# A change to a kernel

A Trainium2 kernel in Tile for eight cores. Each change is traced through the code before it is run; then its result is given, and at the end why.

## The inputs

From the reference program:

~~~python
D_MODEL = 1024
BATCH = 1
SEQ = 256
DEPTH = 2
HEAD_DIM = 64
N_HEADS_A = D_MODEL // (2 * HEAD_DIM)
N_HEADS_B = D_MODEL // (2 * HEAD_DIM)
N_KV_B = max(1, N_HEADS_B // 4)
GROUP_B = N_HEADS_B // N_KV_B
MIX_WIDTH = (N_HEADS_A + N_HEADS_B) * HEAD_DIM
DILATED_CONFIGS = ((128, 1), (512, 4), (2048, 16))
SWA_RADIUS = 128
N_BUCKETS = 32
MAX_DISTANCE = 1024
D_FF = ((8 * D_MODEL // 3 + 127) // 128) * 128
PLE_DIM = 256
EPS = 1e-6
QBLOCK = 128
NEG = -1e30
QKV_WIDTHS = (N_HEADS_A * HEAD_DIM, N_HEADS_A * HEAD_DIM, N_HEADS_A * HEAD_DIM,
              N_HEADS_B * HEAD_DIM, N_KV_B * HEAD_DIM, N_KV_B * HEAD_DIM)
QKV_WIDTH = sum(QKV_WIDTHS)
kernel_name = "hybrid_dilated_swa_macaron_encoder"
_drawn_inputs = setup_float32
def setup_float32(seed: int = 0) -> dict:
    key = jax.random.key(0)
    ks = jax.random.split(key, 20)
    f32 = jnp.float32
    def nrm(k, shape):
        return jax.random.normal(k, shape, f32)
    def w(k, shape, fan_in):
        return nrm(k, shape) * fan_in ** -0.5
    def gain(k, shape):
        return 1.0 + 0.05 * nrm(k, shape)
    return {
        "x": nrm(ks[0], (BATCH, SEQ, D_MODEL)),
        "p": nrm(ks[1], (DEPTH, BATCH, SEQ, PLE_DIM)),
        "rel_bias": 0.5 * nrm(ks[2], (N_BUCKETS, N_HEADS_A + N_HEADS_B)),
        "norm_ffn1": gain(ks[3], (DEPTH, D_MODEL)),
        "ffn1_w_in": w(ks[4], (DEPTH, D_MODEL, 2 * D_FF), D_MODEL),
        "ffn1_w_out": w(ks[5], (DEPTH, D_FF, D_MODEL), D_FF),
        "norm_mix": gain(ks[6], (DEPTH, D_MODEL)),
        "w_qkv": w(ks[7], (DEPTH, D_MODEL, QKV_WIDTH), D_MODEL),
        "q_norm_a": gain(ks[8], (DEPTH, HEAD_DIM)),
        "k_norm_a": gain(ks[9], (DEPTH, HEAD_DIM)),
        "q_norm_b": gain(ks[10], (DEPTH, HEAD_DIM)),
        "k_norm_b": gain(ks[11], (DEPTH, HEAD_DIM)),
        "sink_b": 0.5 * nrm(ks[12], (DEPTH, N_HEADS_B)),
        "w_o": w(ks[13], (DEPTH, MIX_WIDTH, D_MODEL), MIX_WIDTH),
        "norm_ffn2": gain(ks[14], (DEPTH, D_MODEL)),
        "ffn2_w_in": w(ks[15], (DEPTH, D_MODEL, 2 * D_FF), D_MODEL),
        "ffn2_w_out": w(ks[16], (DEPTH, D_FF, D_MODEL), D_FF),
        "norm_ple": gain(ks[17], (DEPTH, D_MODEL)),
        "w_ple_gate": w(ks[18], (DEPTH, D_MODEL, D_MODEL), D_MODEL),
        "w_ple_proj": w(ks[19], (DEPTH, PLE_DIM, D_MODEL), PLE_DIM),
    }
def setup_float32(seed=0):
    import zlib
    import numpy as np
    out = dict(_drawn_inputs(seed))
    spreads = {}
    factors = {'norm_mix': 3.77,
     'q_norm_a': 8.0,
     'k_norm_a': 8.0,
     'q_norm_b': 8.0,
     'k_norm_b': 8.0,
     'sink_b': 8.0,
     'norm_ple': 4.935}
    for name, (base, spread) in spreads.items():
        noise = np.random.default_rng([zlib.crc32(name.encode()), seed]).standard_normal(out[name].shape)
        drawn = base * np.exp(spread * noise) if base else spread * noise
        out[name] = __import__('jax').numpy.asarray(drawn.astype(out[name].dtype))
    for name, factor in factors.items():
        out[name] = (out[name] * factor).astype(out[name].dtype)
    return out
def setup_inputs():
    return {k: jnp.asarray(v).astype(jnp.bfloat16) for k, v in setup_float32(0).items()}
~~~

## The kernel

This version passes the check below.

~~~python
import math
import numpy as np
import concourse.bass as bass
import concourse.tile as tile
from concourse import mybir
F = mybir.ActivationFunctionType
A = mybir.AluOpType
AX = mybir.AxisListType
BF = mybir.dt.bfloat16
F32 = mybir.dt.float32
F16 = mybir.dt.float16
I32 = mybir.dt.int32
U16 = mybir.dt.uint16
P = 128
EPS = 1e-6
NEG = -1e30
LW = 136
WARM = 256
FF = 352
GROUPS = [list(range(8))]
ALL = ("core_a", "core_b", "hbm")
def input_shard_spec():
    return {
        "ffn1_w_out": (None, ALL, None),
        "ffn2_w_out": (None, ALL, None),
        "w_o": (None, None, ALL),
        "w_ple_gate": (None, None, ALL),
        "w_ple_proj": (None, None, ALL),
    }
def _buckets():
    rel = np.arange(512) - 255
    n = np.abs(rel)
    nf = np.maximum(n, 1).astype(np.float32)
    large = 8 + (np.log(nf / np.float32(8)) / np.float32(math.log(128.0)) * np.float32(8)).astype(np.int32)
    large = np.minimum(large, 15)
    b = np.where(rel > 0, 16, 0) + np.where(n < 8, n, large)
    one = np.zeros((32, 512), np.float32)
    one[b, np.arange(512)] = 1.0
    return one
def _masks():
    i = np.arange(256)[:, None]
    j = np.arange(256)[None, :]
    d = np.abs(i - j)
    n = (d <= 64).astype(np.int32) + ((i - j) % 4 == 0) + ((i - j) % 16 == 0)
    a = np.where(n > 0, np.log(np.maximum(n, 1).astype(np.float64)), NEG)
    b = np.where(d <= 128, 0.0, NEG)
    m = np.stack([a, b], axis=1).astype(np.float32)
    return np.ascontiguousarray(m.reshape(2, 128, 2, 256).transpose(1, 0, 2, 3))
def kernel(tc, ins, outs):
    import contextlib
    import ml_dtypes
    nc = tc.nc
    V, S, T, G, SP = nc.vector, nc.scalar, nc.tensor, nc.gpsimd, nc.sync
    spid = SP.partition_id()
    vpid = V.partition_id()
    bf16 = ml_dtypes.bfloat16
    with contextlib.ExitStack() as es:
        cp = es.enter_context(tc.sbuf_pool(name="const", bufs=1))
        wp = es.enter_context(tc.sbuf_pool(name="weights", bufs=1))
        tp = es.enter_context(tc.sbuf_pool(name="temps", bufs=2))
        ps_gu = es.enter_context(tc.psum_pool(name="ps_gu", bufs=3))
        ps_fo = es.enter_context(tc.psum_pool(name="ps_fo", bufs=2))
        ps_idle = es.enter_context(tc.psum_pool(name="ps_idle", bufs=1))
        ps_sm = es.enter_context(tc.psum_pool(name="ps_sm", bufs=2))
        KINDS = ["a1", "hi", "lo", "ao", "x2", "a2", "xp", "xo"]
        every = {}
        for l in range(2):
            for kd in KINDS:
                dt = {"lo": U16}.get(kd, F16)
                if l == 1 and kd == "xo":
                    dt = BF
                for h in range(2):
                    every[l, kd, h] = cp.tile([P, 8, LW if kd == "lo" else P], dt, name=f"every_{kd}{l}{h}")
        slots = {key: i for i, key in enumerate(every)}
        cc = es.enter_context(
            tc.collective(replica_groups=GROUPS, shared_outs=[e[:] for e in every.values()], sems=len(every))
        )
        PACE = {
            (0, "a1", 0): 0, (0, "a1", 1): 0, (0, "mix", 0): 0, (0, "mix", 1): 19, (0, "ao", 0): 0, (0, "ao", 1): 0,
            (0, "x2", 0): 0, (0, "x2", 1): 11, (0, "a2", 0): 0, (0, "a2", 1): 0,
            (0, "xo", 0): 0, (0, "xo", 1): 6, (1, "a1", 0): 0, (1, "a1", 1): 0, (1, "mix", 0): 0, (1, "mix", 1): 17,
            (1, "ao", 0): 0, (1, "ao", 1): 0, (1, "a2", 0): 0, (1, "a2", 1): 0,
        }
        WARMUP = {
            "start": 11, "x": 3, "a1": (2, 2), "sto": 4, "mix": 1, "scores": 2, "soft": 12, "pa": 2,
            "pt": 2, "po": 3, "ao": (2, 1), "x2": 6, "a2": (2, 5), "xp": 4, "gt": 3, "xo": (2, 8),
        }
        def exchange(key, src, **pattern):
            dst, sem = every[key], cc.sems[slots[key]]
            inc = cc.remote_dma_broadcast_einops(dst[:], src[:], remote_sem=sem, **pattern)
            cc.wait_inc(sem, inc, acquire=[dst[:]])
            return dst
        def gather(l, kd, h, msg):
            return exchange((l, kd, h), msg, repeat="R p f -> S p R f")
        def alltoall(l, kd, h, src):
            return exchange((l, kd, h), src, rearrange="R p S f -> S p R f")
        es.enter_context(tc.manual_schedule())
        pending = []
        SYNC = mybir.DependencyInfo(mybir.DependencyClass.Sync, mybir.DependencyReason.DATA)
        def later(out, src):
            pending.append((out, src))
        def pace(n, after=None):
            for _ in range(min(n, len(pending))):
                out, src = pending.pop(0)
                d = SP.dma_start(out=out, in_=src)
                if after is not None:
                    tc.add_manual_dep(d.ins, after.ins.name, SYNC, reason="pace the loads")
        W = {}
        def load_in(l, f):
            w = W["in", l, f] = wp.tile([P, 8, 2 * FF], BF, name=f"win{l}{f}", tag="win", bufs=3)
            src = ins[f"ffn{f}_w_in"][l].rearrange("(k p) c -> p k c", p=P)
            for g in range(2):
                for k in range(0, 8, 2):
                    later(
                        w[:, k : k + 2, g * FF : (g + 1) * FF],
                        src[:, k : k + 2, bass.ds(spid * FF + g * 2816, FF)],
                    )
        def load_out(l, f):
            w = W["out", l, f] = wp.tile([P, 3, 1024], BF, name=f"wout{l}{f}", tag="wout", bufs=3)
            src = ins[f"ffn{f}_w_out"][l]
            for k in range(3):
                n = min(P, FF - k * P)
                later(w[0:n, k, :], src[k * P : k * P + n, :])
        def load_qkv(l):
            w = W["qkv", l] = wp.tile([P, 8, 384], BF, name=f"wqkv{l}")
            src = ins["w_qkv"][l].rearrange("(k p) c -> p k c", p=P)
            kv = spid // 4
            for j, at in enumerate(
                [spid * 64 + 512, kv * 64 + 2048, spid * 64, spid * 64 + 1536, spid * 64 + 1024, kv * 64 + 2176]
            ):
                later(w[:, :, j * 64 : (j + 1) * 64], src[:, :, bass.ds(at, 64)])
        def load_o(l):
            w = W["o", l] = wp.tile([P, 8, P], BF, name=f"wo{l}")
            for a in range(2):
                later(
                    w[64 * a : 64 * (a + 1), :, :],
                    ins["w_o"][l, 512 * a : 512 * (a + 1)].rearrange("(k p) c -> p k c", p=64),
                )
        def load_gate(l):
            w = W["gate", l] = wp.tile([P, 8, P], BF, name=f"wgate{l}")
            src = ins["w_ple_gate"][l].rearrange("(k p) c -> p k c", p=P)
            for k in range(0, 8, 4):
                later(w[:, k : k + 4, :], src[:, k : k + 4, :])
        def load_pp(l):
            later(pr[:, l], ins["p"][l, 0].rearrange("(t p) c -> p t c", p=P))
            later(wproj[:, l], ins["w_ple_proj"][l].rearrange("(k p) c -> p k c", p=P))
        onehot_d = nc.inline_tensor(_buckets().astype(bf16), name="onehot_const")
        mask_d = nc.inline_tensor(_masks(), name="mask_const")
        ident_d = nc.inline_tensor(np.eye(128, dtype=np.float32).astype(bf16), name="ident_const")
        identf_d = nc.inline_tensor(np.eye(128, dtype=np.float32), name="identf_const")
        ident = cp.tile([P, P], BF, name="ident")
        nrm = cp.tile([48, P], BF, name="nrm")
        nrm1 = cp.tile([16, P], BF, name="nrm1")
        rel = cp.tile([32, 16], BF, name="rel")
        onehot = cp.tile([32, 512], BF, name="onehot")
        qg = cp.tile([P, 2], BF, name="qg")
        kg = cp.tile([P, 2], BF, name="kg")
        snk = cp.tile([P, 16], BF, name="snk")
        identf = cp.tile([P, P], F32, name="identf")
        pr = cp.tile([P, 2, 2, 256], BF, name="pr")
        wproj = cp.tile([P, 2, 2, P], BF, name="wproj")
        bias = cp.tile([P, 2, 2, 256], F32, name="bias")
        def load_norm(eng, out, key):
            eng.dma_start(out=out, in_=ins[key][:, :].rearrange("l (k p) -> (l k) p", p=P))
        xr = cp.tile([P, 2, 1024], BF, name="xr")
        SP.dma_start(out=xr[:, 0, :], in_=ins["x"][0, 0:P, :])
        S.dma_start(out=ident[:], in_=ident_d[:, :])
        load_norm(S, nrm1[:], "norm_ffn1")
        load_in(0, 1)
        pace(4)
        SP.dma_start(out=xr[:, 1, :], in_=ins["x"][0, P : 2 * P, :])
        pace(4)
        load_out(0, 1)
        pace(3)
        for n, key in enumerate(["norm_mix", "norm_ffn2", "norm_ple"]):
            load_norm(SP, nrm[16 * n : 16 * (n + 1), :], key)
        SP.dma_start(out=rel[:], in_=ins["rel_bias"][:, :])
        SP.dma_start(out=onehot[:], in_=onehot_d[:, :])
        load_qkv(0)
        pace(len(pending))
        SP.dma_start(out=identf[:], in_=identf_d[:, :])
        for t, nm in ((qg, "q_norm"), (kg, "k_norm")):
            for a, s in enumerate("ab"):
                SP.dma_start(out=t[64 * a : 64 * (a + 1), :], in_=ins[f"{nm}_{s}"][:, :].rearrange("l e -> e l"))
        SP.dma_start(out=snk[:], in_=ins["sink_b"][:, :].flatten().unsqueeze(0).broadcast_to([P, 16]))
        for t in range(2):
            later(bias[:, t], mask_d[:, t])
        load_o(0)
        load_pp(0)
        load_in(0, 2)
        load_out(0, 2)
        load_gate(0)
        load_in(1, 1)
        load_out(1, 1)
        load_qkv(1)
        load_o(1)
        load_pp(1)
        load_in(1, 2)
        load_out(1, 2)
        load_gate(1)
        ones = cp.tile([P, 1], BF, name="ones")
        V.memset(ones[:], 1.0)
        idle = cp.tile([P, P + WARM], BF, name="idle")
        V.memset(idle[:], 0.0)
        idle_ps = ps_idle.tile([P, WARM], F32, name="idle_ps")
        def tr_tile(n, dtype, pool=ps_sm, tag="sm"):
            t = pool.tile([P, n], dtype, name="tr", tag=tag)
            return t[:]
        def warm(n):
            for _ in range(n):
                T.matmul(idle_ps[:], lhsT=idle[:, 0:P], rhs=idle[:, P:], start=True, stop=True)
        mhalf = cp.tile([P, 4], F32, name="mhalf")
        V.memset(mhalf[:], -0.5)
        qT = cp.tile([P, 2, 2, P], F32, name="qT")
        G.memset(qT[:], 0.0)
        kT = cp.tile([P, 2, P], F32, name="kT")
        ident16 = cp.tile([P, P], F16, name="ident16")
        V.tensor_copy(ident16[:], ident[:])
        warm(WARMUP["start"])
        gains = cp.tile([P, 64], F32, name="gains")
        def load_gains(src, n):
            gps = tr_tile(16 * n, BF)
            T.transpose(gps, src[:], ident[0 : 16 * n, 0 : 16 * n])
            V.tensor_copy(gains[:, 64 - 16 * n :] if n > 1 else gains[:, 0:16], gps)
        mygain = cp.tile([P, 2], F32, name="mygain")
        units = []
        def prescale_later(w, n, l, c0, c1):
            for k in range(8):
                units.append((w, k, 16 * n + 8 * l + k, c0, c1))
        def prescale(n, eng=V):
            for _ in range(min(n, len(units))):
                w, k, c, c0, c1 = units.pop(0)
                out, in_, g = w[:, k, c0:c1].bitcast(F16), w[:, k, c0:c1], gains[:, c : c + 1]
                if eng is V:
                    V.tensor_scalar(out, in_, g, None, op0=A.mult)
                else:
                    S.activation(out, in_, F.Copy, scale=g)
        resid = [tp.tile([P, P], F32, name="resid", bufs=4) for h in range(2)]
        xT = [cp.tile([P, 8, P], F16, name=f"xT{h}") for h in range(2)]
        def load_x(h):
            for q in range(2):
                xps = ps_fo.tile([P, 4, P], BF, name="xps", tag="fo")
                for k in range(4):
                    c = 4 * q + k
                    T.transpose(xps[:, k, :], xr[:, h, c * P : (c + 1) * P], ident[:])
                for k in range(4):
                    c = 4 * q + k
                    if q:
                        S.activation(xT[h][:, c, :], xps[:, k, :], F.Copy, scale=gains[:, c : c + 1])
                    else:
                        V.tensor_scalar(xT[h][:, c, :], xps[:, k, :], gains[:, c : c + 1], None, op0=A.mult)
        def x_squares(h):
            st = cp.tile([P, 1], F32, name=f"stx{h}")
            junk = tp.tile([P, 1024], BF, name="junk", bufs=1)
            S.activation(junk[:], xr[:, h, :], F.Square, accum_out=st[:])
            return st
        own = [cp.tile([P, P], BF, name=f"own{h}") for h in range(2)]
        def own_x(h):
            V.tensor_copy(own[h][:], xr[:, h, bass.ds(vpid * P, P)])
        def own_xT(h):
            ops = tr_tile(P, BF)
            T.transpose(ops, own[h][:], ident[:])
            V.tensor_copy(resid[h][:], ops)
        def squares(xT):
            sq = tp.tile([P, 8, P], BF, name="sq")
            V.tensor_tensor(sq[:], xT[:], xT[:], op=A.mult)
            return sq
        def row_sums(sq):
            st = ps_sm.tile([P, 1], F32, name="st", tag="sm")
            for k in range(8):
                T.matmul(st[:], lhsT=sq[:, k, :], rhs=ones[:], start=(k == 0), stop=(k == 7))
            return st
        def half_rstd(st):
            v4 = tp.tile([P, 1], F32, name="v4")
            V.tensor_scalar(v4[:], st[:], 4.0 / 1024, 4 * EPS, op0=A.mult, op1=A.add)
            rh = tp.tile([P, 1], F32, name="rh")
            G.tensor_tensor(rh[:], v4[:], mhalf[:, 0:1], op=A.pow)
            return v4, rh
        acts = [cp.tile([P, 3 * P], F16, name=f"act{i}") for i in range(2)]
        for t in acts:
            G.memset(t[:, FF:], 0.0)
        class FfnIn:
            def __init__(self, l, f, xT, st=None):
                self.w, self.xT, self.st = W["in", l, f], xT, st
                self.scaled = st is None
                self.sq = squares(xT) if self.scaled else None
            def mm(self, c, o, ks):
                for k in ks:
                    rhs = self.w[:, k, c * FF : (c + 1) * FF]
                    T.matmul(
                        o[:], lhsT=self.xT[:, k, :], rhs=rhs.bitcast(F16) if self.scaled else rhs,
                        start=(k == 0), stop=(k == 7),
                    )
            def gate(self):
                self.g = ps_gu.tile([P, FF], F32, name="g", tag="gu")
                self.mm(0, self.g, range(6))
                if self.scaled:
                    self.st = row_sums(self.sq)
                self.mm(0, self.g, range(6, 8))
            def rstd(self):
                v4, self.rh = half_rstd(self.st)
                self.rq = tp.tile([P, 1], F32, name="rq")
                V.reciprocal(self.rq[:], v4[:])
            def gate_act(self):
                th = tp.tile([P, FF], F32, name="th")
                S.activation(th[:], self.g[:], F.Tanh, scale=self.rh[:])
                self.a = tp.tile([P, FF], F32, name="a")
                V.scalar_tensor_tensor(self.a[:], th[:], 1.0, self.g[:], op0=A.add, op1=A.mult)
            def up(self):
                self.u = ps_gu.tile([P, FF], F32, name="u", tag="gu")
                self.mm(1, self.u, range(8))
            def up_act(self):
                self.act = acts.pop(0)
                acts.append(self.act)
                V.scalar_tensor_tensor(self.act[:, 0:FF], self.a[:], self.rq[:], self.u[:], op0=A.mult, op1=A.mult)
            def transposed(self):
                tps = tr_tile(3 * P, F16).rearrange("p (k r) -> p k r", k=3)
                for k in range(3):
                    T.transpose(tps[:, k, :], self.act[:, k * P : (k + 1) * P], ident16[:])
                self.actT = tp.tile([P, 3, P], F16, name="actT")
                V.tensor_copy(self.actT[:], tps)
        def ffn(l, f, xs):
            fa, fb = [FfnIn(l, f, xs[h]) for h in range(2)]
            fa.gate()
            fa.rstd()
            fa.gate_act()
            fa.up()
            fa.up_act()
            fb.gate()
            fb.rstd()
            fa.transposed()
            fb.gate_act()
            fb.up()
            fb.up_act()
            return [ffn_part(l, f, 0, fa, fb.transposed), ffn_part(l, f, 1, fb)]
        def ffn_part(l, f, h, half, between=None):
            kd = f"a{f}"
            part, last = ffn_out(l, f, half, between)
            out = alltoall(l, kd, h, part)
            pace(PACE[l, kd, h], last)
            return out
        def ffn_out(l, f, half, between=None):
            wo = W["out", l, f]
            part = tp.tile([P, 8, P], F16, name="part")
            for q in range(2):
                fo = ps_fo.tile([P, 4, P], F32, name="fo", tag="fo")
                for m in range(4):
                    c = (4 * q + m) * P
                    for k in range(3):
                        n = min(P, FF - k * P)
                        T.matmul(
                            fo[:, m, :], lhsT=wo[0:n, k, c : c + P], rhs=half.actT[0:n, k, :], start=(k == 0), stop=(k == 2)
                        )
                if q == 0:
                    V.tensor_copy(part[:, 0:4, :], fo[:])
                    if between:
                        between()
                else:
                    last = S.copy(part[:, 4:8, :], fo[:])
            return part, last
        def summed(parts):
            s = ps_sm.tile([P, P], F32, name="s", tag="sm")
            for r in range(8):
                T.matmul(s[:], lhsT=ident16[:], rhs=parts[:, r, :], start=(r == 0), stop=(r == 7))
            return s
        def new_resid(h, delta):
            new = tp.tile([P, P], F32, name="resid", bufs=4)
            V.tensor_tensor(new[:], delta[:], resid[h][:], op=A.add)
            resid[h] = new
            return new
        def update(l, kd, h, delta):
            msg = tp.tile([P, P], F16, name="msg", bufs=4)
            last = V.tensor_tensor(msg[:], delta[:], resid[h][:], op=A.add)
            out = gather(l, kd, h, msg)
            new_resid(h, delta)
            pace(PACE.get((l, kd, h), 0), last)
            return out
        def update_mix(l, h, delta):
            new = new_resid(h, delta)
            g = mygain[:, l : l + 1]
            sq = tp.tile([P, P], BF, name="sqo")
            S.activation(sq[:], new[:], F.Square)
            hi = tp.tile([P, P], F16, name="hi")
            V.tensor_scalar(hi[:], new[:], g, None, op0=A.mult)
            xh = gather(l, "hi", h, hi)
            lo = tp.tile([P, LW], U16, name="lo")
            nc.vector.memset(lo[:, P + 2 : LW], 0)
            V.scalar_tensor_tensor(lo[:, 0:P].bitcast(BF), new[:], g, hi[:], op0=A.mult, op1=A.subtract)
            warm(WARMUP["sto"])
            st = ps_sm.tile([P, 1], F32, name="sto", tag="sm")
            T.matmul(st[:], lhsT=sq[:], rhs=ones[:], start=True, stop=True)
            last = S.copy(lo[:, P : P + 2].bitcast(F32), st[:])
            xl = gather(l, "lo", h, lo)
            pace(PACE[l, "mix", h], last)
            return xh, xl
        def qk_mm(l, xs, c0, c1, pool, tag):
            xh, xl = xs
            w = W["qkv", l]
            o = pool.tile([P, c1 - c0], F32, name="o", tag=tag)
            for k in range(8):
                T.matmul(o[:], lhsT=xh[:, k, :], rhs=w[:, k, c0:c1], start=(k == 0), stop=False)
            for k in range(8):
                T.matmul(o[:], lhsT=xl[:, k, 0:P].bitcast(BF), rhs=w[:, k, c0:c1], start=False, stop=(k == 7))
            return o
        def v_mm(l, xs):
            o = ps_gu.tile([P, 2, P], F32, name="ov", tag="gu")
            for h in range(2):
                for k in range(8):
                    T.matmul(
                        o[:, h, :], lhsT=xs[h][0][:, k, :], rhs=W["qkv", l][:, k, 256:384], start=(k == 0), stop=(k == 7)
                    )
            return o
        def mix_rstd(xl):
            st = tp.tile([P, 1], F32, name="stm")
            V.tensor_reduce(st[:], xl[:, :, P : P + 2].bitcast(F32).rearrange("p r o -> p o r"), axis=AX.X, op=A.add)
            vx = tp.tile([P, 1], F32, name="vx")
            V.tensor_scalar(vx[:], st[:], 1.0 / 1024, EPS, op0=A.mult, op1=A.add)
            ve = tp.tile([P, 1], F32, name="ve")
            V.tensor_scalar(ve[:], vx[:], EPS, None, op0=A.mult)
            rx = tp.tile([P, 1], F32, name="rx")
            G.tensor_tensor(rx[:], vx[:], mhalf[:, 0:1], op=A.pow)
            return ve, rx
        def head_squares(o, n):
            sq = tp.tile([P, n, 64], F32, name=f"sq{n}")
            S.activation(sq[:], o[:, 0 : 64 * n], F.Square)
            return sq
        def head_rstd(sq, n, ve):
            ss = tp.tile([P, n], F32, name=f"ss{n}")
            V.tensor_reduce(ss[:], sq[:], axis=AX.X, op=A.add)
            v5 = tp.tile([P, n], F32, name=f"vh{n}")
            V.tensor_scalar(v5[:], ss[:], 1.0 / 64, ve[:], op0=A.mult, op1=A.add)
            rs = tp.tile([P, n], F32, name=f"rs{n}")
            G.tensor_tensor(rs[:], v5[:], mhalf[:, 0:n], op=A.pow)
            return rs
        def head_scale(o, n, rs):
            qk = tp.tile([P, n, 64], F32, name=f"qk{n}")
            V.tensor_tensor(
                qk[:],
                o[:, 0 : 64 * n].rearrange("p (a e) -> p a e", a=n),
                rs[:].unsqueeze(2).broadcast_to([P, n, 64]),
                op=A.mult,
            )
            return qk
        def k_transpose(l, h, k):
            tk = tr_tile(P, F32, ps_fo, "fo") if h else tr_tile(P, F32)
            T.transpose(tk, k, identf[:])
            V.tensor_scalar(kT[:, h, :], tk, kgf[:, l : l + 1], None, op0=A.mult)
        def q_transpose(l, h, q):
            tq = tr_tile(P, F32, ps_fo, "fo") if h else tr_tile(P, F32)
            T.transpose(tq, q, identf[:])
            for a in range(2):
                r = slice(64 * a, 64 * (a + 1))
                S.activation(qT[r, h, a, :], tq[r, :], F.Copy, scale=qgf[r, l : l + 1])
        def scores(h):
            s = ps_gu.tile([P, 2, 256], F32, name="s", tag="gu")
            for a in range(2):
                T.matmul(s[:, a, :], lhsT=qT[:, h, a, :], rhs=kT[:], start=True, stop=True)
            return s
        def softmax(l, h, s):
            lg, m = lgs[h], tp.tile([P, 2], F32, name="m")
            p = tp.tile([P, 2, 257], F16, name="p")
            den = tp.tile([P, 2], F32, name="den")
            for a in range(2):
                V.tensor_tensor_reduce(
                    out=lg[:, a, 0:256], in0=s[:, a, :], in1=bias[:, h, a, :], scale=-1.0,
                    scalar=snkf[:, l : l + 1] if a else -NEG,
                    op0=A.add, op1=A.min, accum_out=m[:, a : a + 1],
                )
                S.activation(
                    p[:, a, 0 : 256 + a], lg[:, a, 0 : 256 + a], F.Exp, bias=m[:, a : a + 1], scale=-1.0,
                    accum_out=den[:, a : a + 1],
                )
            return p, den
        def normalize(p, den):
            rd = tp.tile([P, 2], F32, name="rd")
            V.reciprocal(rd[:], den[:])
            dg = tp.tile([P, 2, P], F16, name="dg")
            for a in range(2):
                V.tensor_scalar(dg[:, a, :], ident16[:], rd[:, a : a + 1], None, op0=A.mult)
            return dg
        def attend_transpose(p, dg):
            pT = tp.tile([P, 2, 2, P], F16, name="pT")
            for kt in range(2):
                pool, tag = (ps_gu, "gu") if kt else (ps_fo, "fo")
                tps = pool.tile([P, 2, P], F32, name="pt", tag=tag)
                for a in range(2):
                    T.matmul(
                        tps[:, a, :], lhsT=p[:, a, kt * P : (kt + 1) * P], rhs=dg[:, a, :], start=True, stop=True
                    )
                if kt:
                    V.tensor_copy(pT[:, kt], tps[:])
                else:
                    S.copy(pT[:, kt], tps[:])
            return pT
        def attend(l, h, pT):
            o = ps_sm.tile([P, P], F32, name="oT", tag="sm")
            for a in range(2):
                c = slice(64 * a, 64 * (a + 1))
                for kt in range(2):
                    T.matmul(o[c, :], lhsT=vv[:, kt, c], rhs=pT[:, kt, a, :], start=(kt == 0), stop=(kt == 1))
            msg = tp.tile([P, P], F16, name="msg", bufs=4)
            last = V.tensor_copy(msg[:], o[:])
            out = gather(l, "ao", h, msg)
            pace(PACE[l, "ao", h], last)
            return out
        def proj(l, oT):
            w = W["o", l]
            s = ps_sm.tile([P, P], F32, name="wo", tag="sm")
            for r in range(8):
                T.matmul(s[:], lhsT=w[:, r, :], rhs=oT[:, r, :], start=(r == 0), stop=(r == 7))
            return s
        def ple_gate(l, xT):
            w = W["gate", l]
            gram = ps_sm.tile([P, P], F32, name="gram", tag="sm")
            for k in range(8):
                T.matmul(gram[:], lhsT=xT[:, k, :], rhs=xT[:, k, :], start=(k == 0), stop=(k == 7))
            junk = tp.tile([P, P], BF, name="gramd", bufs=1)
            v4 = tp.tile([P, 1], F32, name="v4")
            V.tensor_tensor_reduce(
                out=junk[:], in0=gram[:], in1=ident[:], scale=4.0 / 1024, scalar=4 * EPS, op0=A.mult, op1=A.add,
                accum_out=v4[:],
            )
            rh = tp.tile([P, 1], F32, name="rh")
            G.tensor_tensor(rh[:], v4[:], mhalf[:, 0:1], op=A.pow)
            gt = ps_gu.tile([P, P], F32, name="gt", tag="gu")
            for k in range(8):
                T.matmul(gt[:], lhsT=xT[:, k, :], rhs=w[:, k, :].bitcast(F16), start=(k == 0), stop=(k == 7))
            th = tp.tile([P, P], F32, name="pth")
            S.activation(th[:], gt[:], F.Tanh, scale=rh[:])
            return th
        qgf = cp.tile([P, 2], F32, name="qgf")
        kgf = cp.tile([P, 2], F32, name="kgf")
        snkf = cp.tile([P, 2], F32, name="snkf")
        lgs = [cp.tile([P, 2, 257], F32, name=f"lg{h}") for h in range(2)]
        pph = [[cp.tile([P, P], F32, name=f"pph{l}{h}") for h in range(2)] for l in range(2)]
        tbs = []
        tabs = [cp.tile([32, P], BF, name=f"tab{a}") for a in range(2)]
        def make_tabs():
            for a in range(2):
                V.tensor_copy(tabs[a][:], rel[:, bass.ds(vpid + 8 * a, 1)].broadcast_to([32, P]))
        def make_tables():
            scr = nc.dram_tensor("bias_scratch", [2, P, 512], BF)
            for a in range(2):
                gp = ps_gu.tile([P, 512], F32, name="gp", tag="gu")
                T.matmul(gp[:], lhsT=tabs[a][:], rhs=onehot[:], start=True, stop=True)
                gs = xr[:, a, 0:512]
                S.copy(gs, gp[:])
                SP.dma_start(out=scr[a], in_=gs)
            for a in range(2):
                tb = tp.tile([P, 2, 256], BF, name="tb")
                for t in range(2):
                    src = scr[a]
                    skew = bass.AP(src.tensor, a * P * 512 + 255 - 128 * t, [[511, P], [1, 256]])
                    SP.dma_start(out=tb[:, t, :], in_=skew)
                tbs.append(tb)
        def make_gains():
            V.tensor_scalar(qgf[:], qg[:], 0.125, None, op0=A.mult)
            V.tensor_copy(kgf[:], kg[:])
            for l in range(2):
                V.tensor_scalar(snkf[:, l : l + 1], snk[:, bass.ds(vpid + 8 * l, 1)], -1.0, None, op0=A.mult)
        def make_bias():
            for a in range(2):
                (V if a else G).tensor_tensor(bias[:, :, a, :], bias[:, :, a, :], tbs[a][:], op=A.add)
        def transpose_p(l):
            pT = tp.tile([P, 2, 256], BF, name="plT", bufs=1)
            tps = tr_tile(512, BF).rearrange("p (k r) -> p k r", k=2)
            for k in range(2):
                for t in range(2):
                    T.transpose(tps[:, k, t * P : (t + 1) * P], pr[:, l, t, k * P : (k + 1) * P], ident[:])
            S.copy(pT[:], tps)
            return pT
        def project_p(l, pT):
            for t in range(2):
                o = ps_sm.tile([P, P], F32, name="ppo", tag="sm")
                for k in range(2):
                    T.matmul(
                        o[:], lhsT=pT[:, k, t * P : (t + 1) * P], rhs=wproj[:, l, k, :], start=(k == 0), stop=(k == 1)
                    )
                V.tensor_scalar(pph[l][t][:], o[:], 0.5, None, op0=A.mult)
        H = range(2)
        cur = xT
        for l in range(2):
            vv = cp.tile([P, 2, P], F16, name=f"vv{l}")
            if l == 0:
                load_gains(nrm1, 1)
                sts = [x_squares(0)]
                load_x(0)
                own_x(0)
                warm(WARMUP["x"])
                fa = FfnIn(0, 1, xT[0], sts[0])
                fa.gate()
                fa.rstd()
                fa.gate_act()
                load_x(1)
                own_x(1)
                sts.append(x_squares(1))
                fa.up()
                fa.up_act()
                fb = FfnIn(0, 1, xT[1], sts[1])
                fb.gate()
                fb.rstd()
                fa.transposed()
                fb.gate_act()
                fb.up()
                fb.up_act()
                parts = [ffn_part(0, 1, 0, fa, fb.transposed)]
                for h in H:
                    own_xT(h)
                load_gains(nrm, 3)
                for i in range(2):
                    V.tensor_copy(mygain[:, i : i + 1], gains[:, bass.ds(vpid + 16 + 8 * i, 1)])
                make_tabs()
                parts.append(ffn_part(0, 1, 1, fb))
                make_tables()
            else:
                parts = ffn(l, 1, cur)
            xs = []
            for h in H:
                warm(WARMUP["a1"][h])
                xs.append(update_mix(l, h, summed(parts[h])))
            warm(WARMUP["mix"])
            if l == 0:
                make_gains()
            oa = qk_mm(l, xs[0], 0, 256, ps_gu, "gu")
            obk = qk_mm(l, xs[1], 0, 128, ps_fo, "fo")
            obq = qk_mm(l, xs[1], 128, 256, ps_gu, "gu")
            ov = v_mm(l, xs)
            vea, rxa = mix_rstd(xs[0][1])
            veb, rxb = mix_rstd(xs[1][1])
            rsa = head_rstd(head_squares(oa, 4), 4, vea)
            rsk = head_rstd(head_squares(obk, 2), 2, veb)
            rsq = head_rstd(head_squares(obq, 2), 2, veb)
            qka = head_scale(oa, 4, rsa)
            kb = head_scale(obk, 2, rsk)
            k_transpose(l, 0, qka[:, 0:2, :])
            q_transpose(l, 0, qka[:, 2:4, :])
            k_transpose(l, 1, kb[:])
            qb = head_scale(obq, 2, rsq)
            q_transpose(l, 1, qb[:])
            S.activation(vv[:, 0, :], ov[:, 0, :], F.Copy, scale=rxa[:])
            S.activation(vv[:, 1, :], ov[:, 1, :], F.Copy, scale=rxb[:])
            if l == 0:
                make_bias()
            for g in range(2):
                prescale_later(W["in", l, 2], 2, l, g * FF, (g + 1) * FF)
            warm(WARMUP["scores"])
            sc = [scores(0)]
            sc.append(scores(1))
            for h in H:
                V.tensor_copy(lgs[h][:, 1, 256:257], snkf[:, l : l + 1])
            prescale(5)
            sm = [softmax(l, h, sc[h]) for h in H]
            warm(WARMUP["soft"])
            dg = [normalize(*sm[h]) for h in H]
            pT = [attend_transpose(sm[0][0], dg[0])]
            warm(WARMUP["pa"])
            pT.append(attend_transpose(sm[1][0], dg[1]))
            warm(WARMUP["pt"])
            oT = [attend(l, h, pT[h]) for h in H]
            plT = transpose_p(l)
            prescale(4)
            warm(WARMUP["po"])
            project_p(l, plT)
            prescale(4, S)
            last_units = units[:]
            units.clear()
            prescale_later(W["gate", l], 3, l, 0, P)
            prescale(8, S)
            cur = []
            for h in H:
                warm(WARMUP["ao"][h])
                cur.append(update(l, "x2", h, proj(l, oT[h])))
            warm(WARMUP["x2"])
            units.extend(last_units)
            prescale(len(units))
            parts = ffn(l, 2, cur)
            if l == 0:
                prescale_later(W["in", 1, 1], 0, 1, 0, 2 * FF)
                prescale(3)
            prescale(min(4, len(units)), S)
            cur = []
            for h in H:
                warm(WARMUP["a2"][h])
                cur.append(update(l, "xp", h, summed(parts[h])))
            warm(WARMUP["xp"])
            if l == 0:
                prescale(len(units))
                ths = [ple_gate(l, cur[h]) for h in H]
                warm(WARMUP["gt"])
                cur = []
                for h in H:
                    dl = tp.tile([P, P], F16, name="dl")
                    V.scalar_tensor_tensor(dl[:], ths[h][:], 1.0, pph[l][h][:], op0=A.add, op1=A.mult)
                    dT = ps_sm.tile([P, P], F32, name="dT", tag="sm")
                    T.matmul(dT[:], lhsT=dl[:], rhs=ident16[:], start=True, stop=True)
                    warm(WARMUP["xo"][h])
                    cur.append(update(l, "xo", h, dT))
            else:
                base, ths = [], []
                for h in H:
                    ths.append(ple_gate(l, cur[h]))
                    xrow = tr_tile(P, F32)
                    T.transpose(xrow, resid[h][:], identf[:])
                    b = tp.tile([P, P], F32, name="base")
                    V.tensor_tensor(b[:], xrow, pph[l][h][:], op=A.add)
                    base.append(b)
                for h in H:
                    dl = tp.tile([P, P], F32, name="dlf")
                    V.tensor_tensor(dl[:], ths[h][:], pph[l][h][:], op=A.mult)
                    msg = tp.tile([P, P], BF, name="msgo")
                    V.tensor_tensor(msg[:], dl[:], base[h][:], op=A.add)
                    full = gather(l, "xo", h, msg)
                    SP.dma_start(
                        out=outs[0][0, h * P : (h + 1) * P, :], in_=full[:].rearrange("p r f -> p (r f)")
                    )
        assert not pending and not units
~~~

## The check

Each version is built for the chip and then run in the instruction-level simulator with its race detector on. The run must end, and the outputs must be finite and agree with the reference within bounds. A version can fail by a data race, a semaphore race, a deadlock, NaN or inf, wrong values, a read of memory that it has not written, or a refusal by the build. The simulator fills memory that was never written with NaN and refuses most reads of bytes that still belong to an earlier tile. Tile gives a tile its slot at its first write; tiles of one tag take their slots in the order in which the code first writes them, while other ready work may be reordered; a deadlock over slots is found when the kernel is built.

## Change 1, to the kernel above

~~~diff
--- before.py
+++ after.py
@@ -82,7 +82,7 @@
             (1, "ao", 0): 0, (1, "ao", 1): 0, (1, "a2", 0): 0, (1, "a2", 1): 0,
         }
         WARMUP = {
-            "start": 11, "x": 3, "a1": (2, 2), "sto": 4, "mix": 1, "scores": 2, "soft": 12, "pa": 2,
+            "start": 11, "x": 3, "a1": (2, 2), "sto": 4, "mix": 1, "scores": 2, "soft": 9, "pa": 1,
             "pt": 2, "po": 3, "ao": (2, 1), "x2": 6, "a2": (2, 5), "xp": 4, "gt": 3, "xo": (2, 8),
         }
         def exchange(key, src, **pattern):
@@ -211,8 +211,7 @@
                 T.matmul(idle_ps[:], lhsT=idle[:, 0:P], rhs=idle[:, P:], start=True, stop=True)
         mhalf = cp.tile([P, 4], F32, name="mhalf")
         V.memset(mhalf[:], -0.5)
-        qT = cp.tile([P, 2, 2, P], F32, name="qT")
-        G.memset(qT[:], 0.0)
+        qT = cp.tile([P, 2, P], F32, name="qT")
         kT = cp.tile([P, 2, P], F32, name="kT")
         ident16 = cp.tile([P, P], F16, name="ident16")
         V.tensor_copy(ident16[:], ident[:])
@@ -448,14 +447,10 @@
         def q_transpose(l, h, q):
             tq = tr_tile(P, F32, ps_fo, "fo") if h else tr_tile(P, F32)
             T.transpose(tq, q, identf[:])
-            for a in range(2):
-                r = slice(64 * a, 64 * (a + 1))
-                S.activation(qT[r, h, a, :], tq[r, :], F.Copy, scale=qgf[r, l : l + 1])
-        def scores(h):
-            s = ps_gu.tile([P, 2, 256], F32, name="s", tag="gu")
-            for a in range(2):
-                T.matmul(s[:, a, :], lhsT=qT[:, h, a, :], rhs=kT[:], start=True, stop=True)
-            return s
+            S.activation(qT[:, h, :], tq, F.Copy, scale=qgf[:, l : l + 1])
+        def score(s, h, a):
+            r = slice(64 * a, 64 * (a + 1))
+            T.matmul(s[:, a, :], lhsT=qT[r, h, :], rhs=kT[r], start=True, stop=True)
         def softmax(l, h, s):
             lg, m = lgs[h], tp.tile([P, 2], F32, name="m")
             p = tp.tile([P, 2, 257], F16, name="p")
@@ -499,7 +494,7 @@
                 for kt in range(2):
                     T.matmul(o[c, :], lhsT=vv[:, kt, c], rhs=pT[:, kt, a, :], start=(kt == 0), stop=(kt == 1))
             msg = tp.tile([P, P], F16, name="msg", bufs=4)
-            last = V.tensor_copy(msg[:], o[:])
+            last = V.tensor_copy(msg[:], o[:]) if h else S.copy(msg[:], o[:])
             out = gather(l, "ao", h, msg)
             pace(PACE[l, "ao", h], last)
             return out
@@ -577,6 +572,15 @@
                         o[:], lhsT=pT[:, k, t * P : (t + 1) * P], rhs=wproj[:, l, k, :], start=(k == 0), stop=(k == 1)
                     )
                 V.tensor_scalar(pph[l][t][:], o[:], 0.5, None, op0=A.mult)
+        def out_delta(h, th):
+            dl = tp.tile([P, P], F32, name="dlf")
+            V.tensor_tensor(dl[:], th[:], pph[1][h][:], op=A.mult)
+            return dl
+        def out_rows(h, dl, base):
+            msg = tp.tile([P, P], BF, name="msgo")
+            V.tensor_tensor(msg[:], dl[:], base[:], op=A.add)
+            full = gather(1, "xo", h, msg)
+            SP.dma_start(out=outs[0][0, h * P : (h + 1) * P, :], in_=full[:].rearrange("p r f -> p (r f)"))
         H = range(2)
         cur = xT
         for l in range(2):
@@ -629,26 +633,29 @@
             veb, rxb = mix_rstd(xs[1][1])
             rsa = head_rstd(head_squares(oa, 4), 4, vea)
             rsk = head_rstd(head_squares(obk, 2), 2, veb)
+            qka = head_scale(oa, 4, rsa)
             rsq = head_rstd(head_squares(obq, 2), 2, veb)
-            qka = head_scale(oa, 4, rsa)
             kb = head_scale(obk, 2, rsk)
             k_transpose(l, 0, qka[:, 0:2, :])
             q_transpose(l, 0, qka[:, 2:4, :])
             k_transpose(l, 1, kb[:])
             qb = head_scale(obq, 2, rsq)
+            for h in H:
+                V.tensor_copy(lgs[h][:, 1, 256:257], snkf[:, l : l + 1])
+            warm(WARMUP["scores"])
+            sc = [ps_gu.tile([P, 2, 256], F32, name="s", tag="gu") for h in H]
+            score(sc[0], 0, 0)
             q_transpose(l, 1, qb[:])
+            score(sc[0], 0, 1)
+            for a in range(2):
+                score(sc[1], 1, a)
             S.activation(vv[:, 0, :], ov[:, 0, :], F.Copy, scale=rxa[:])
             S.activation(vv[:, 1, :], ov[:, 1, :], F.Copy, scale=rxb[:])
             if l == 0:
                 make_bias()
             for g in range(2):
                 prescale_later(W["in", l, 2], 2, l, g * FF, (g + 1) * FF)
-            warm(WARMUP["scores"])
-            sc = [scores(0)]
-            sc.append(scores(1))
-            for h in H:
-                V.tensor_copy(lgs[h][:, 1, 256:257], snkf[:, l : l + 1])
-            prescale(5)
+            prescale(2)
             sm = [softmax(l, h, sc[h]) for h in H]
             warm(WARMUP["soft"])
             dg = [normalize(*sm[h]) for h in H]
@@ -701,16 +708,11 @@
                     ths.append(ple_gate(l, cur[h]))
                     xrow = tr_tile(P, F32)
                     T.transpose(xrow, resid[h][:], identf[:])
+                    if h:
+                        dl = out_delta(0, ths[0])
+                        out_rows(0, dl, base[0])
                     b = tp.tile([P, P], F32, name="base")
                     V.tensor_tensor(b[:], xrow, pph[l][h][:], op=A.add)
                     base.append(b)
-                for h in H:
-                    dl = tp.tile([P, P], F32, name="dlf")
-                    V.tensor_tensor(dl[:], ths[h][:], pph[l][h][:], op=A.mult)
-                    msg = tp.tile([P, P], BF, name="msgo")
-                    V.tensor_tensor(msg[:], dl[:], base[h][:], op=A.add)
-                    full = gather(l, "xo", h, msg)
-                    SP.dma_start(
-                        out=outs[0][0, h * P : (h + 1) * P, :], in_=full[:].rearrange("p r f -> p (r f)")
-                    )
+                out_rows(1, out_delta(1, ths[1]), base[1])
         assert not pending and not units
~~~

### Trace

1. The hunks, in the diff's order.
 - `WARMUP`: "soft" 12 to 9, "pa" 2 to 1. Only matmuls into `idle_ps` are affected.
 - `qT`: [P,2,2,P] to [P,2,P] F32; its `G.memset` is removed.
 - `q_transpose`: one activation over 128 partitions replaces two over 64. `scores(h)` becomes `score(s, h, a)`, whose operands are `qT[r, h, :]` and `kT[r]`.
 - `attend`: for h=0 the copy of `o` moves to ScalarE.
 - `out_delta` and `out_rows`: new helpers, tags "dlf" and "msgo", keys (1,"xo",h).
 - Mix section: `qka` comes before `rsq`; the `lgs` sink copies, the "scores" warm-up and the scores move up; `sc` tiles (tag "gu") are made in a list; `prescale(5)` becomes `prescale(2)`.
 - Tail of layer 1: row block 0 is sent before `base` of h=1.

2. Warm-up. `warm(n)` writes `idle_ps` from `idle`, and nothing reads `idle_ps`. Nine or one matmuls in place of twelve or two change no value and no slot. This closes at `T.matmul(idle_ps[:], ...)`.

3. Is every byte of the smaller `qT` written before it is read? `S.activation(qT[:, h, :], tq, F.Copy, scale=qgf[:, l : l + 1])` writes 128 partitions by 128 columns for each h. `score(sc[0],0,0)` reads h=0, after `q_transpose(l,0,...)`; h=1 is read only after `q_transpose(l,1,...)`. `tq` is already an AP, because `tr_tile` returns `t[:]`. `qgf` is filled by `make_gains` when l is 0. The zeros mattered only for the padded K=128 form, and no zero padding is needed by K=64. Coverage is complete.

4. Does K=64 give the same product? Transposing `q` of shape [P,2,64] puts head 0 in partitions 0–63 and head 1 in 64–127. `kT` has the same arrangement. For a=0, `r` is 0:64; for a=1, it is 64:128. Operands start in the same partition, 0 or 64, both permitted tile positions. Moving data are 2×128 = 256 columns, and the output `s[:, a, :]` has 256. Arithmetic and shapes agree.

5. What array tile and which bank does each new matmul use? `s` is [P,2,256] F32: 2·256·4 = 2048 bytes per partition, exactly one bank. a=0 fills bytes 0–1023, a=1 fills 1024–2047, both over all four quadrants. The row tile follows the operands' start partition: a=0 occupies rows 0–63 of the array, a=1 rows 64–127. The outputs therefore come from disjoint row tiles into one bank and the same quadrants.

6. Does anything order these two writes? For `sc[1]` the code is:
 `for a in range(2): score(sc[1], 1, a)`.
 Under `tc.manual_schedule()` the two are adjacent on the TensorE queue. Both read `qT[:, 1, :]` and `kT`, which are ready together once the activation for h=1 is done, and both share the slot wait of one tile. a=1 needs no result of a=0. No line puts a wait on a=0's completion between them.

7. Is queue order enough? The Trainium skill's TensorE page says that matmuls on different row groups run concurrently, with starts about 4 ns apart; finishing in program order does not keep their writes from overlapping. The skill's PSUM page says that different row tiles may not access one bank at the same time, that the ISA does not restrict it, and that software must synchronise them; measured, a collision is raised at 4 or more fp32 columns per matmul. Here there are 256. Tile gives two TensorE instructions only queue order, and that exact case is the exception to its bank safety: each row tile needs its own PSUM tile. The two halves here share one `s`. The suspicion stands: an unordered pair of writes, a bank conflict.

8. The pair of `sc[0]`. `score(sc[0],0,0)` is followed by `q_transpose(l,1,...)`, whose `T.transpose(tq, q, identf[:])` uses all 128 rows, then by `score(sc[0],0,1)`. The full-row transpose stands between the row tiles, so this pair is less exposed than that of `sc[1]`. Do other places already mix row tiles in a bank? `ffn_out` uses `[0:n]` with n = 128 or 96, both starting at row 0 and overlapping; `make_tables` uses 32 rows at 0, one bank for each `gp`; `attend` uses column tiles (outputs at 0 and 64) with all 128 rows. `score` alone makes disjoint row tiles, and the removed zero-padded form had K=128 in both calls.

9. Flags. Each score has `start=True`, clearing the bits of the whole bank, but each is a single-matmul group. The second clears only bits of finished data, so no sum is lost. This closes by itself.

10. Slots of "gu" (3 buffers): `oa`, `obq`, `ov`, then s0, s1. s0 follows `oa`, whose readers `head_squares` and `qka = head_scale(oa, 4, rsa)` come earlier. s1 follows `obq`, read last by `qb = head_scale(obq, 2, rsq)`, also earlier than s1's first write. The next "gu" tile, `pt` for kt=1, follows `ov`, whose two `vv` activations are written before the softmax. The list comprehension takes no slot. In "fo", `tq` for h=1 waits on `obk`, last read by `kb`. No cycle.

11. VectorE order: `qka` now waits for `rsa` before `rsq`'s reduction is issued; `rsa` comes from GpSimd work queued earlier. The `lgs` copies read `snkf`, written by `make_gains`; in layer 1 they overwrite column 256 after layer 0's exponentials, a tracked hazard. No fault.

12. Prescale counts: 16 units for `W["in", l, 2]`. Two, four and four take 10; `last_units` holds 6. The gate's 8 are consumed by `prescale(8, S)`, then `units.extend(last_units)` and `prescale(len(units))` take the 6 before `ffn(l, 2, cur)`. `assert not pending and not units` holds as far as units go.

13. `attend`: `S.copy(msg[:], o[:])` reads PSUM F32 and writes SBUF F16, legal for ScalarE; it returns an instruction as `last`, as in `ffn_out`.

14. Tail: in trip h=1, `ths[0]` and `base[0]` exist before `out_rows(0, dl, base[0])`. `xrow` of h=1 takes the "sm" slot of `xrow` h=0 (order gram, xrow, gram, xrow over two buffers), released by the addition into `base[0]`. "dlf" and "msgo" have two buffers for two tiles. Keys (1,"xo",0) and (1,"xo",1) keep their own semaphores and order. `pph[1][h]` was written by `project_p`. Nothing fails here.

15. Weighing: data coverage, slots, counts and semaphores close. The one fault is the adjacent pair in `sc[1]`: row tiles 0 and 64 writing one bank with nothing but queue order between them, met first in layer 0. The forecast is a PSUM bank conflict; the doubt is whether the simulator models the overlap of row tiles, since the values themselves would otherwise be right.

Verdict before the run: it fails with a data race (chance of passing: 35 in 100).

### Result

The version failed with a data race.

~~~text
concourse.bass_interp.WorkerRaceCondition: Worker process crashed during simulation: 1 (exit code 1), 2 (exit code 1), 3 (exit code 1), 4 (exit code 1), 5 (exit code 1), 6 (exit code 1), 7 (exit code 1), 8 (exit code 1)
Worker 1 raised bass_rust.PsumBankConflict: PSUM bank conflict (core 0): PE WRITE(s_683) and the earlier PE WRITE(s_683) both use PSUM bank 0, partitions 0-31, and nothing orders them: the earlier instruction is PE instruction #442 and engine PE is only synchronized with PE instructions through #437. PSUM collision: two Tensor Engine matmuls from different row tiles (stationary operands at SBUF partitions 0 and 64, tiling mode 64x128) write the same PSUM bank quadrant (partitions 0-127 and 0-127) without ordering. The PE array runs different row tiles of one tiling mode concurrently; on trn2 t [cut]
Prior Instruction I-685 :  PE Matmult wait:S[Activation_88]>=24 out=[dt.float32@s_683_set:[[512, 128], [1, 256]]] in=[dt.float32@kT_223_set:[[256, 64], [1, 256]], dt.float32@qT_222_set:[[256, 64], [1, 128]]] start_tensor_calc=True stop_tensor_calc=True tile_size=(64, 128) tile_position=(0, 0)  update:S[PE_88]++1 layer=timed_kernel
Current Instruction I-689 :  PE Matmult out=[dt.float32@s_683_set+256:[[512, 128], [1, 256]]] in=[dt.float32@kT_223_set+16384:[[256, 64], [1, 256]], dt.float32@qT_222_set+16384:[[256, 64], [1, 128]]] start_tensor_calc=True stop_tensor_calc=True tile_size=(64, 128) tile_position=(64, 0)  update:S[PE_88]++1 layer=timed_kernel
Prior Instruction Traceback:
File "kernel.py", line 647, in kernel
score(sc[0], 0, 0)
File "kernel.py", line 453, in score
T.matmul(s[:, a, :], lhsT=qT[r, h, :], rhs=kT[r], start=True, stop=True)
~~~

## Trying a fix

Steps 5 to 7 found it; the message names `sc[0]`: I-685 and I-689, positions (0, 0) and (64, 0), bank 0. For the checker, step 8's transpose does not order them; `sc[1]` repeats the slip. Each row tile needs its own bank; indexing `sc` by `a` adds none.

~~~diff
--- before.py
+++ after.py
@@ -451,5 +451,5 @@
         def score(s, h, a):
             r = slice(64 * a, 64 * (a + 1))
-            T.matmul(s[:, a, :], lhsT=qT[r, h, :], rhs=kT[r], start=True, stop=True)
+            T.matmul(s[:, h, :], lhsT=qT[r, h, :], rhs=kT[r], start=True, stop=True)
         def softmax(l, h, s):
             lg, m = lgs[h], tp.tile([P, 2], F32, name="m")
@@ -458,5 +458,5 @@
             for a in range(2):
                 V.tensor_tensor_reduce(
-                    out=lg[:, a, 0:256], in0=s[:, a, :], in1=bias[:, h, a, :], scale=-1.0,
+                    out=lg[:, a, 0:256], in0=s[a][:, h, :], in1=bias[:, h, a, :], scale=-1.0,
                     scalar=snkf[:, l : l + 1] if a else -NEG,
                     op0=A.add, op1=A.min, accum_out=m[:, a : a + 1],
@@ -647,7 +647,7 @@
             score(sc[0], 0, 0)
             q_transpose(l, 1, qb[:])
-            score(sc[0], 0, 1)
-            for a in range(2):
-                score(sc[1], 1, a)
+            score(sc[1], 0, 1)
+            for a in range(2):
+                score(sc[a], 1, a)
             S.activation(vv[:, 0, :], ov[:, 0, :], F.Copy, scale=rxa[:])
             S.activation(vv[:, 1, :], ov[:, 1, :], F.Copy, scale=rxb[:])
@@ -657,5 +657,5 @@
                 prescale_later(W["in", l, 2], 2, l, g * FF, (g + 1) * FF)
             prescale(2)
-            sm = [softmax(l, h, sc[h]) for h in H]
+            sm = [softmax(l, h, sc) for h in H]
             warm(WARMUP["soft"])
             dg = [normalize(*sm[h]) for h in H]
~~~

Each score bank now receives one row tile only, so no pair of row tiles meets in it. There are still two one-bank "gu" tiles; `qb` releases `obq` before the second is first written. Both tiles now live until softmax of h=1, which precedes the attention transposes, so no slot cycle appears. The second `start=True` in a bank follows a finished single-matmul group. The remaining risk is a fault elsewhere that the first stop hid. Chance of passing: 88 in 100.

The patched version passed the check.

The patched version passes, and it has not been run on a chip. The run confirms that indexing `sc` by `a` clears the conflict for both values of h, so the fault is cured without a wait between the two row tiles. The try's "Each row tile needs its own bank" is stricter than the rule: a wait on the first matmul's completion would also order two row tiles in one bank. It gives up an overlap: softmax of h=0 reads the banks that the scores of h=1 also write, so it follows those scores, and both slots stay held until softmax of h=1. No other printed place needs mending.

## Why change 1 failed

Different row tiles of one tiling mode may not write one bank quadrant at once, and software must order them. The rule is in the Trainium skill's PSUM page and in the message. Before the change the padded `qT` ran both halves with K=128, so there were no two row tiles to collide.

On a chip (not run) the adjacent pair of `sc[1]` would likely collide by the skill; for the reported pair, with a full-array transpose likely between, no run here shows whether it would.

The trace in hindsight. The forecast was right, and step 7 decided it. Step 15 is false in "The one fault is the adjacent pair in `sc[1]`": the check stops earlier, at the two halves of `sc[0]`. Step 8's "so this pair is less exposed" misjudged that pair for the checker, which did not take the transpose between as ordering. The doubt whether the simulator models row-tile overlap did not matter: its race detector reports two such row tiles when nothing that it credits orders them. Recounted and sound: 2048 bytes per tile, 16 − 10 = 6 prescale units, 96 rows in the last `ffn_out` chunk. The failing run never reached the `sc[1]` pair; in the patched version its halves lie in separate tiles too.

To carry over. When a padded K=128 matmul becomes K=64 slices at partitions 0 and 64, check that the two row tiles write different PSUM tiles, or that a wait on the first one's completion stands before the second. Queue order, even with a full-array transpose in between, did not satisfy the checker here.
